# A change to a kernel

A Trainium2 kernel in Tile. Each change is traced through the code before it is run; then its result is given, and at the end why.

## The inputs

From the reference program:

~~~python
D_MODEL = 1024
BATCH = 1
SEQ = 1024
DEPTH = 2
N_META = 16
NORM_EPS = 1e-6
SSM_D_INNER = 2 * D_MODEL
SSM_HEAD_DIM = 64
SSM_HEADS = SSM_D_INNER // SSM_HEAD_DIM
SSM_GROUPS = 4
SSM_HEADS_PER_GROUP = SSM_HEADS // SSM_GROUPS
SSM_STATE = 128
SSM_CONV = 4
SSM_CHUNK = 256
SSM_CONV_DIM = SSM_D_INNER + 2 * SSM_GROUPS * SSM_STATE
SSM_IN_DIM = SSM_D_INNER + SSM_CONV_DIM + SSM_HEADS
SB_HEAD_DIM = 64
SB_HEADS = D_MODEL // SB_HEAD_DIM
SB_WIDTH = SB_HEADS * SB_HEAD_DIM
SB_Q_BLOCK = 128
D_FF = 256 * ((8 * D_MODEL // 3 + 255) // 256)
FFN_CONV = 3
kernel_name = 'hybrid_ssd_stickbreaking_yoco'
_drawn_inputs = setup_inputs
def setup_inputs(seed: int = 0) -> dict:
    key = jax.random.key(seed)
    ks = jax.random.split(key, 32)
    n_a = DEPTH // 2
    n_b = DEPTH - n_a
    f32 = jnp.float32
    def nrm(k, shape, scale):
        return jax.random.normal(k, shape, f32) * scale
    def gain(k, shape):
        return 1.0 + 0.02 * jax.random.normal(k, shape, f32)
    dt0 = jnp.exp(jax.random.uniform(ks[6], (n_a, SSM_HEADS), f32, np.log(1e-3), np.log(1e-1)))
    dt_bias = dt0 + jnp.log(-jnp.expm1(-dt0))
    return {
        'x': jax.random.normal(ks[0], (BATCH, SEQ, D_MODEL), f32),
        'meta_tokens': nrm(ks[1], (N_META, D_MODEL), 1.0),
        'ssd_norm': gain(ks[2], (n_a, D_MODEL)),
        'ssd_w_in': nrm(ks[3], (n_a, D_MODEL, SSM_IN_DIM), D_MODEL ** -0.5),
        'ssd_conv_w': nrm(ks[4], (n_a, SSM_CONV, SSM_CONV_DIM), SSM_CONV ** -0.5),
        'ssd_conv_b': nrm(ks[5], (n_a, SSM_CONV_DIM), 0.02),
        'ssd_dt_bias': dt_bias,
        'ssd_a_log': jnp.log(jax.random.uniform(ks[7], (n_a, SSM_HEADS), f32, 1.0, 16.0)),
        'ssd_d_skip': jax.random.uniform(ks[8], (n_a, SSM_HEADS), f32, 0.5, 1.5),
        'ssd_gate_norm': gain(ks[9], (n_a, SSM_D_INNER)),
        'ssd_w_out': nrm(ks[10], (n_a, SSM_D_INNER, D_MODEL), SSM_D_INNER ** -0.5),
        'kv_norm': gain(ks[11], (D_MODEL,)),
        'w_kv': nrm(ks[12], (D_MODEL, 2 * SB_WIDTH), D_MODEL ** -0.5),
        'sb_norm': gain(ks[13], (n_b, D_MODEL)),
        'sb_w_q': nrm(ks[14], (n_b, D_MODEL, SB_WIDTH), D_MODEL ** -0.5),
        'sb_w_o': nrm(ks[15], (n_b, SB_WIDTH, D_MODEL), SB_WIDTH ** -0.5),
        'ffn_norm': gain(ks[16], (DEPTH, D_MODEL)),
        'ffn_w_up': nrm(ks[17], (DEPTH, D_MODEL, 2 * D_FF), D_MODEL ** -0.5),
        'ffn_conv_w': nrm(ks[18], (DEPTH, FFN_CONV, 2 * D_FF), FFN_CONV ** -0.5),
        'ffn_conv_b': nrm(ks[19], (DEPTH, 2 * D_FF), 0.02),
        'ffn_w_down': nrm(ks[20], (DEPTH, D_FF, D_MODEL), D_FF ** -0.5),
        'final_norm': gain(ks[21], (D_MODEL,)),
    }
def setup_inputs(seed=0):
    import zlib
    import numpy as np
    out = dict(_drawn_inputs(seed))
    spreads = {}
    factors = {'ssd_gate_norm': 3.409,
     'kv_norm': 6.223,
     'sb_norm': 8.0,
     'ffn_norm': 3.678,
     'ffn_conv_b': 3.706,
     'final_norm': 2.754}
    for name, (base, spread) in spreads.items():
        noise = np.random.default_rng([zlib.crc32(name.encode()), seed]).standard_normal(out[name].shape)
        drawn = base * np.exp(spread * noise) if base else spread * noise
        out[name] = jnp.asarray(drawn.astype(out[name].dtype))
    for name, factor in factors.items():
        out[name] = (out[name] * factor).astype(out[name].dtype)
    return out
~~~

## The kernel

This version passes the check below.

~~~python
from contextlib import ExitStack
import concourse.bass as bass
import concourse.tile as tile
from concourse import mybir
from concourse._compat import with_exitstack
F32 = mybir.dt.float32
F32R = mybir.dt.float32r
AF = mybir.ActivationFunctionType
ALU = mybir.AluOpType
P = 128
D = 1024
KD = D // P
META = 16
SEQ = 1024
L = META + SEQ
EPS = 1e-6
CB = 116
CH = [(c * CB, min(CB, L - c * CB)) for c in range(9)]
TT = [(0, 348), (348, 348), (696, 344)]
TW = 352
HALO = 4
GROUPS = 4
GH = 8
HEADS = GROUPS * GH
DI = 2048
ST = 128
FF = 2816
KF = FF // P
PAIRS = 8
SCALE = 0.125
_PAR = {}
_n = 0
for _name, _w in (
    ("ssd_norm", KD), ("ffn_norm0", KD), ("ffn_norm1", KD), ("kv_norm", KD), ("sb_norm", KD), ("final_norm", KD),
    ("gate_norm", 16), ("ssd_conv_b", 24), ("ssd_conv_w", 24 * 4),
    ("ffn_conv_b0", 44), ("ffn_conv_b1", 44), ("ffn_conv_w0", 44 * 3), ("ffn_conv_w1", 44 * 3),
):
    _PAR[_name] = (_n, _w)
    _n += _w
NPAR = _n
class Trunk:
    def __init__(self, ctx, tc, a):
        self.tc, self.nc, self.a = tc, tc.nc, a
        nc = self.nc
        self.cp = ctx.enter_context(tc.tile_pool(name="cp", bufs=1))
        self.tp = ctx.enter_context(tc.tile_pool(name="tp", bufs=84))
        self.up = ctx.enter_context(tc.tile_pool(name="up", bufs=8))
        self.wp = ctx.enter_context(tc.tile_pool(name="wp", bufs=3))
        self.mp = ctx.enter_context(tc.tile_pool(name="mp", bufs=4, space=bass.MemoryType.PSUM))
        self.sp = ctx.enter_context(tc.tile_pool(name="sp", bufs=4, space=bass.MemoryType.PSUM))
        self.dp = ctx.enter_context(tc.tile_pool(name="dp", bufs=1, space=bass.MemoryType.DRAM))
        self.n = 0
        self.consts()
    def nm(self, s):
        self.n += 1
        return f"{s}_{self.n}"
    def T(self, s, dt=F32):
        return self.tp.tile([P, TW], dt, tag="T", name=self.nm(s))
    def tmp(self, s):
        return self.up.tile([P, TW], F32, tag="U", name=self.nm(s))
    def mm(self, s="mm"):
        return self.mp.tile([P, 512], F32, tag="mm", name=self.nm(s))
    def sm(self, s="sm"):
        return self.sp.tile([P, 512], F32, tag="sm", name=self.nm(s))
    def par(self, name, i=0, w=1):
        o, _ = _PAR[name]
        return self.params[:, o + i : o + i + w]
    def consts(self):
        nc, cp = self.nc, self.cp
        self.params = cp.tile([P, NPAR], F32, tag="params", name="params")
        nc.gpsimd.dma_start(self.params, self.a["params"])
        self.ident = cp.tile([P, P], F32, tag="ident", name="ident")
        nc.gpsimd.memset(self.ident, 0.0)
        nc.gpsimd.affine_select(out=self.ident, in_=self.ident, compare_op=ALU.not_equal, fill=1.0, base=0,
                                pattern=[[-1, P]], channel_multiplier=1)
        self.mean_d = cp.tile([P, P], F32, tag="mean_d", name="mean_d")
        nc.vector.memset(self.mean_d, 1.0 / D)
        self.mean_g = cp.tile([P, P], F32, tag="mean_g", name="mean_g")
        nc.vector.memset(self.mean_g, GROUPS / DI)
        self.one = cp.tile([P, 1], F32, tag="one", name="one")
        nc.vector.memset(self.one, 1.0)
        self.zero = cp.tile([P, HALO], F32, tag="zero", name="zero")
        nc.vector.memset(self.zero, 0.0)
        self.past = cp.tile([P, CB], F32, tag="past", name="past")
        nc.gpsimd.memset(self.past, 1.0)
        nc.gpsimd.affine_select(out=self.past, in_=self.past, compare_op=ALU.is_ge, fill=0.0, base=0,
                                pattern=[[1, CB]], channel_multiplier=-1)
        self.seen = cp.tile([P, CB], F32, tag="seen", name="seen")
        nc.gpsimd.memset(self.seen, 1.0)
        nc.gpsimd.affine_select(out=self.seen, in_=self.seen, compare_op=ALU.is_gt, fill=0.0, base=0,
                                pattern=[[-1, CB]], channel_multiplier=1)
        self.unseen = cp.tile([P, CB], F32, tag="unseen", name="unseen")
        nc.gpsimd.memset(self.unseen, 0.0)
        nc.gpsimd.affine_select(out=self.unseen, in_=self.unseen, compare_op=ALU.is_gt, fill=1.0, base=0,
                                pattern=[[-1, CB]], channel_multiplier=1)
    def load_w(self, src, n, gain=None, pool=None, tags=("wh", "wl"), bufs=None):
        nc = self.nc
        pool = pool or self.wp
        w32 = self.wp.tile([P, 1024], F32, tag="w32", name=self.nm("w32"))
        nc.sync.dma_start(w32[:, :n], src)
        if gain is not None:
            v = w32[:, :n].rearrange("p (k c) -> p k c", k=KD)
            g = gain.unsqueeze(2).to_broadcast([P, KD, n // KD])
            nc.gpsimd.tensor_tensor(v, v, g, op=ALU.mult)
        wh = pool.tile([P, 1024], F32R, tag=tags[0], name=self.nm("wh"))
        wl = pool.tile([P, 1024], F32R, tag=tags[1], name=self.nm("wl"))
        nc.scalar.activation(wh[:, :n], w32[:, :n], AF.Copy)
        nc.gpsimd.tensor_tensor(wl[:, :n], w32[:, :n], wh[:, :n].bitcast(F32), op=ALU.subtract)
        return wh, wl
    def mm3(self, out, wh, wl, uh, ul, first, last):
        mm = self.nc.tensor.matmul
        mm(out, wh, uh, start=first, stop=False)
        mm(out, wh, ul, start=False, stop=False)
        mm(out, wl, uh, start=False, stop=last)
    def split(self, t, n, s):
        nc = self.nc
        hi, lo = self.T(s + "h", F32R), self.T(s + "l", F32R)
        nc.scalar.activation(hi[:, :n], t[:, :n], AF.Copy)
        nc.vector.tensor_tensor(lo[:, :n], t[:, :n], hi[:, :n].bitcast(F32), op=ALU.subtract)
        return hi, lo
    def rstd(self, acc, n, mean):
        nc = self.nc
        ps = self.sm("ms")
        nc.tensor.matmul(ps[:, :n], mean, acc[:, :n], start=True, stop=True)
        y, b = self.tmp("y"), acc
        nc.scalar.activation(y[:, :n], ps[:, :n], AF.Ln)
        nc.scalar.activation(y[:, :n], y[:, :n], AF.Exp, scale=-0.5)
        nc.vector.tensor_tensor(b[:, :n], y[:, :n], y[:, :n], op=ALU.mult)
        nc.vector.tensor_tensor(b[:, :n], b[:, :n], ps[:, :n], op=ALU.mult)
        nc.vector.tensor_scalar(b[:, :n], b[:, :n], -0.5, 1.5, op0=ALU.mult, op1=ALU.add)
        nc.vector.tensor_tensor(y[:, :n], y[:, :n], b[:, :n], op=ALU.mult)
        return y
    def square_sum(self, tiles, n, width):
        nc = self.nc
        acc = None
        for i, t in enumerate(tiles):
            q = self.tmp("sq")
            nc.scalar.activation(q[:, :n], t[:, :n], AF.Square)
            if i == 0:
                acc = q
            elif i == 1:
                nc.vector.scalar_tensor_tensor(acc[:, :n], acc[:, :n], EPS * width / P, q[:, :n], op0=ALU.add, op1=ALU.add)
            else:
                nc.vector.tensor_tensor(acc[:, :n], acc[:, :n], q[:, :n], op=ALU.add)
        return acc
    def norm(self, h, j, gain, prev, halo=True):
        nc = self.nc
        n = TT[j][1]
        r = self.rstd(self.square_sum([h[k][j] for k in range(KD)], n, D), n, self.mean_d)
        out = []
        for k in range(KD):
            u = self.tmp("u")
            if gain is None:
                nc.vector.tensor_tensor(u[:, :n], h[k][j][:, :n], r[:, :n], op=ALU.mult)
            else:
                nc.vector.scalar_tensor_tensor(u[:, :n], h[k][j][:, :n], self.par(gain, k), r[:, :n], op0=ALU.mult, op1=ALU.mult)
            hi, lo = self.T("uh", F32R), self.T("ul", F32R)
            if halo:
                for t, i in ((hi, 0), (lo, 1)):
                    src = self.zero if j == 0 else prev[k][i][:, TT[j - 1][1] : TT[j - 1][1] + HALO].bitcast(F32)
                    nc.scalar.activation(t[:, :HALO], src, AF.Copy)
            nc.scalar.activation(hi[:, HALO : HALO + n], u[:, :n], AF.Copy)
            nc.vector.tensor_tensor(lo[:, HALO : HALO + n], u[:, :n], hi[:, HALO : HALO + n].bitcast(F32), op=ALU.subtract)
            out.append((hi, lo))
        return out
    def project(self, w, u, j, halo, m=P, kb=KD):
        n = TT[j][1]
        ps = self.mm()
        o, e = HALO - halo, HALO + n
        for k in range(kb):
            hi, lo = u[j][k]
            self.mm3(ps[:m, : halo + n], w[0][:, k * m : k * m + m], w[1][:, k * m : k * m + m], hi[:, o:e], lo[:, o:e], k == 0, k == kb - 1)
        return ps
    def conv(self, ps, out, n, taps, halo, wcol, bcol):
        nc = self.nc
        o = halo - taps + 1
        nc.scalar.activation(out, ps[:, o : o + n], AF.Identity, scale=wcol(0), bias=bcol)
        for i in range(1, taps):
            nc.vector.scalar_tensor_tensor(out, ps[:, o + i : o + i + n], wcol(i), out, op0=ALU.mult, op1=ALU.add)
    def load_x(self, pool):
        nc, a = self.nc, self.a
        h = [[None] * 3 for _ in range(KD)]
        for j in range(3):
            xs = []
            for c in range(3 * j, 3 * j + 3):
                t0, n = CH[c]
                xt = pool.tile([P, 1024], F32, tag="D", name=self.nm("xin"))
                if c == 0:
                    nc.sync.dma_start(xt[:META, :], a["meta"])
                    nc.scalar.dma_start(xt[META:n, :], a["x"][: n - META, :])
                else:
                    (nc.sync if c % 2 else nc.scalar).dma_start(xt[:n, :], a["x"][t0 - META : t0 - META + n, :])
                xs.append(xt)
            for k in range(KD):
                ps = self.mm("xT")
                for i in range(3):
                    n = CH[3 * j + i][1]
                    nc.tensor.transpose(ps[:, i * CB : i * CB + n], xs[i][:n, k * P : k * P + P], self.ident[:n, :n])
                t = self.T("h")
                n = TT[j][1]
                if k % 2:
                    nc.scalar.activation(t[:, :n], ps[:, :n], AF.Copy)
                else:
                    nc.vector.tensor_copy(t[:, :n], ps[:, :n])
                h[k][j] = t
        return h
    def spill(self, tiles, name, js=range(3)):
        d = self.dp.tile([len(tiles), P, L], F32, tag=name, name=name)
        for j in js:
            self.spill_tile(tiles, d, j)
        return d
    def spill_tile(self, tiles, d, j):
        t0, n = TT[j]
        for k in range(len(tiles)):
            self.nc.gpsimd.dma_start(d[k, :, t0 : t0 + n], tiles[k][j][:, :n])
    def fetch(self, d, k, j, s):
        t0, n = TT[j]
        t = self.T(s)
        self.nc.sync.dma_start(t[:, :n], d[k, :, t0 : t0 + n])
        return t
    def accumulate(self, h, f, j, w, ks):
        n = TT[j][1]
        ps = self.mm("acc")
        for i, (wt, (hi, lo)) in enumerate(ks):
            wh, wl = w(i, f)
            self.mm3(ps[:, :n], wh, wl, hi[:, :n], lo[:, :n], i == 0, i == len(ks) - 1)
        self.nc.vector.tensor_tensor(h[f][j][:, :n], h[f][j][:, :n], ps[:, :n], op=ALU.add)
    def dt_rows(self, u, pool):
        nc, cp, a = self.nc, self.cp, self.a
        H = HEADS
        w = self.load_w(a["w_dt"], KD * H)
        def row(s):
            return pool.tile([P, 1044], F32, tag=s, name=self.nm(s), bufs=1)
        v, e, s, q = row("rv"), row("re"), row("rs"), row("rq")
        for j in range(3):
            t0, n = TT[j]
            ps = self.project(w, u, j, 0, m=H)
            nc.scalar.activation(v[:H, t0 : t0 + n], ps[:H, :n], AF.Identity, bias=self.dtb)
        R = slice(0, H), slice(0, L)
        tt, stt, ts = nc.vector.tensor_tensor, nc.vector.scalar_tensor_tensor, nc.vector.tensor_scalar
        stt(e[R], v[R], -1.0, v[R], op0=ALU.mult, op1=ALU.min)
        nc.scalar.activation(e[R], e[R], AF.Exp)
        ts(q[R], e[R], 2.0, None, op0=ALU.add)
        nc.vector.reciprocal(q[R], q[R])
        tt(s[R], e[R], q[R], op=ALU.mult)
        tt(e[R], s[R], s[R], op=ALU.mult)
        ts(q[R], e[R], 1.0 / 17.0, None, op0=ALU.mult)
        for c in (15, 13, 11, 9, 7, 5, 3):
            stt(q[R], q[R], 1.0 / c, e[R], op0=ALU.add, op1=ALU.mult)
        stt(q[R], q[R], 1.0, s[R], op0=ALU.add, op1=ALU.mult)
        ts(q[R], q[R], 2.0, None, op0=ALU.mult)
        stt(v[R], v[R], 0.0, q[R], op0=ALU.max, op1=ALU.add)
        ts(e[R], v[R], self.aneg, None, op0=ALU.mult)
        nc.gpsimd.memset(q[R], 1.0)
        nc.gpsimd.memset(q[:H, 0:L:CB], 0.0)
        nc.vector.tensor_tensor_scan(s[R], q[R], e[R], 0.0, ALU.mult, ALU.add)
        nc.scalar.activation(e[R], s[R], AF.Exp)
        nb = 8 * CB
        end = s[:H, CB - 1 : nb : CB].unsqueeze(2).to_broadcast([H, 8, CB])
        tt(q[:H, :nb].rearrange("h (c l) -> h c l", c=8), end, s[:H, :nb].rearrange("h (c l) -> h c l", c=8), op=ALU.subtract)
        nt = L - nb
        tt(q[:H, nb:L], s[:H, L - 1 : L].to_broadcast([H, nt]), s[:H, nb:L], op=ALU.subtract)
        nc.scalar.activation(q[R], q[R], AF.Exp)
        last = pool.tile([H, 8], F32, tag="rlast", name="rlast", bufs=1)
        nc.vector.tensor_copy(last, e[:H, CB - 1 : nb : CB])
        self.acs_d = self.dp.tile([H, L], F32, tag="acs_d", name="acs_d")
        self.ea_d = self.dp.tile([H, L], F32, tag="ea_d", name="ea_d")
        cd_d = self.dp.tile([H, 8], F32, tag="cd_d", name="cd_d")
        nc.gpsimd.dma_start(self.acs_d, s[R])
        nc.gpsimd.dma_start(self.ea_d, e[R])
        nc.gpsimd.dma_start(cd_d, last)
        self.cd = cp.tile([P, H, 8], F32, tag="cd", name="cd")
        nc.gpsimd.dma_start(self.cd, cd_d.unsqueeze(0).to_broadcast([P, H, 8]))
        self.cols = cp.tile([P, 9, 3, H], F32, tag="cols", name="cols")
        for c, (t0, n) in enumerate(CH):
            ps = self.sm("cols")
            for i, src in enumerate((v, s, q)):
                nc.tensor.transpose(ps[:n, i * H : i * H + H], src[:H, t0 : t0 + n], self.ident[:H, :H])
            nc.vector.tensor_copy(self.cols[:n, c].rearrange("p i h -> p (i h)"), ps[:n, : 3 * H])
    def in_block(self, u, col, cv):
        nc = self.nc
        w = self.load_w(self.a["w_in"][col // P], D)
        out = []
        for j in range(3):
            n = TT[j][1]
            ps = self.project(w, u, j, HALO)
            t = self.T("xbc")
            self.conv(ps, t[:, :n], n, 4, HALO, lambda i: self.par("ssd_conv_w", cv * 4 + i), self.par("ssd_conv_b", cv))
            nc.scalar.activation(t[:, :n], t[:, :n], AF.Silu)
            out.append(t)
        return out
    def in_group(self, u, g):
        x = [self.in_block(u, DI + (4 * g + q) * P, 4 * g + q) for q in range(4)]
        b = self.in_block(u, 2 * DI + g * P, 16 + g)
        c = self.in_block(u, 2 * DI + (GROUPS + g) * P, 20 + g)
        return x, b, c
    def ssd(self, g, x, bt, ct, pool):
        nc = self.nc
        h0 = GH * g
        tt = nc.vector.tensor_tensor
        state = None
        for c, (t0, n) in enumerate(CH):
            j, o = c // 3, (c % 3) * CB
            e = o + n
            dk = pool.tile([P, 1024], F32, tag="D", name=self.nm("D"))
            dk = dk[:n, : GH * n].rearrange("p (h l) -> p h l", h=GH)
            nc.sync.dma_start(dk, self.acs_d[h0 : h0 + GH, t0 : t0 + n].unsqueeze(0).to_broadcast([n, GH, n]))
            acs = self.cols[:n, c, 1, h0 : h0 + GH]
            nc.gpsimd.tensor_tensor(dk, dk, acs.unsqueeze(2).to_broadcast([n, GH, n]), op=ALU.subtract)
            nc.vector.tensor_scalar(dk, dk, 0.0, None, op0=ALU.min)
            nc.scalar.activation(dk, dk, AF.Exp)
            pcb = self.sm("cb")
            nc.tensor.matmul(pcb[:n, :n], bt[j][:, o:e], ct[j][:, o:e], start=True, stop=True)
            cbm = pool.tile([P, CB], F32, tag="cbm", name=self.nm("cbm"), bufs=2)
            tt(cbm[:n, :n], pcb[:n, :n], self.past[:n, :n], op=ALU.mult)
            tt(dk, dk, cbm[:n, :n].unsqueeze(1).to_broadcast([n, GH, n]), op=ALU.mult)
            if c:
                ce = pool.tile([P, GH * CB], F32, tag="E", name=self.nm("E"), bufs=2)
                ce = ce[:, : GH * n].rearrange("p (h l) -> p h l", h=GH)
                nc.sync.dma_start(ce, self.ea_d[h0 : h0 + GH, t0 : t0 + n].unsqueeze(0).to_broadcast([P, GH, n]))
                nc.gpsimd.tensor_tensor(ce, ce, ct[j][:, o:e].unsqueeze(1).to_broadcast([P, GH, n]), op=ALU.mult)
            px = self.sm("px")
            for q in range(4):
                nc.tensor.transpose(px[:n, q * P : q * P + P], x[q][j][:, o:e], self.ident)
            px = px[:n].rearrange("p (h d) -> p h d", h=GH)
            xdt = pool.tile([P, GH, 64], F32, tag="xdt", name=self.nm("xdt"), bufs=2)
            tt(xdt[:n], px, self.cols[:n, c, 0, h0 : h0 + GH].unsqueeze(2).to_broadcast([n, GH, 64]), op=ALU.mult)
            py = self.sm("y")
            for i in range(GH):
                q, r = i // 2, 64 * (i % 2)
                y = py[r : r + 64, q * CB : q * CB + n]
                nc.tensor.matmul(y, xdt[:n, i, :], dk[:, i, :], start=True, stop=c == 0)
                if c:
                    nc.tensor.matmul(y, state[:, i, :], ce[:, i, :], start=False, stop=True)
            if c < 8:
                xde = pool.tile([P, GH, 64], F32, tag="xde", name=self.nm("xde"), bufs=2)
                nc.gpsimd.tensor_tensor(xde[:n], xdt[:n], self.cols[:n, c, 2, h0 : h0 + GH].unsqueeze(2).to_broadcast([n, GH, 64]), op=ALU.mult)
                pb = self.sm("pb")
                nc.tensor.transpose(pb[:n, :P], bt[j][:, o:e], self.ident)
                bk = pool.tile([P, P], F32, tag="bk", name=self.nm("bk"), bufs=2)
                nc.scalar.activation(bk[:n], pb[:n, :P], AF.Copy)
                ps = self.sm("S")
                nc.tensor.matmul(ps, bk[:n], xde[:n].rearrange("p h d -> p (h d)"), start=True, stop=True)
                new = pool.tile([P, GH, 64], F32, tag="state", name=self.nm("state"), bufs=2)
                psv = ps.rearrange("p (h d) -> p h d", h=GH)
                if c == 0:
                    nc.scalar.activation(new, psv, AF.Copy)
                else:
                    nc.gpsimd.tensor_tensor(new, state, self.cd[:, h0 : h0 + GH, c].unsqueeze(2).to_broadcast([P, GH, 64]), op=ALU.mult)
                    tt(new, new, psv, op=ALU.add)
                state = new
            for q in range(4):
                nc.vector.scalar_tensor_tensor(x[q][j][:, o:e], x[q][j][:, o:e], self.dskip[:, 4 * g + q : 4 * g + q + 1],
                                               py[:, q * CB : q * CB + n], op0=ALU.mult, op1=ALU.add)
    def gate(self, u, g, x):
        nc = self.nc
        tt = nc.vector.tensor_tensor
        acc = [None] * 3
        for q in range(4):
            w = self.load_w(self.a["w_in"][4 * g + q], D)
            for j in range(3):
                n = TT[j][1]
                ps = self.project(w, u, j, 0)
                z = self.tmp("z")
                nc.scalar.activation(z[:, :n], ps[:, :n], AF.Silu)
                xq = x[q][j]
                tt(xq[:, :n], xq[:, :n], z[:, :n], op=ALU.mult)
                nc.scalar.activation(z[:, :n], xq[:, :n], AF.Square)
                if q == 0:
                    acc[j] = z
                elif q == 1:
                    nc.vector.scalar_tensor_tensor(acc[j][:, :n], acc[j][:, :n], EPS * (DI // GROUPS) / P, z[:, :n], op0=ALU.add, op1=ALU.add)
                else:
                    tt(acc[j][:, :n], acc[j][:, :n], z[:, :n], op=ALU.add)
        for j in range(3):
            n = TT[j][1]
            r = self.rstd(acc[j], n, self.mean_g)
            for q in range(4):
                nc.vector.scalar_tensor_tensor(x[q][j][:, :n], x[q][j][:, :n], self.par("gate_norm", 4 * g + q), r[:, :n], op0=ALU.mult, op1=ALU.mult)
    def mixer(self, pool, fpool):
        nc, cp, a = self.nc, self.cp, self.a
        self.dtb = cp.tile([HEADS, 1], F32, tag="dtb", name="dtb")
        nc.gpsimd.dma_start(self.dtb, a["dt_bias"])
        self.aneg = cp.tile([HEADS, 1], F32, tag="aneg", name="aneg")
        nc.gpsimd.dma_start(self.aneg, a["a_log"])
        nc.scalar.activation(self.aneg, self.aneg, AF.Exp)
        nc.vector.tensor_scalar(self.aneg, self.aneg, -1.0, None, op0=ALU.mult)
        self.dskip = cp.tile([P, 16], F32, tag="dskip", name="dskip")
        for i in range(2):
            nc.gpsimd.dma_start(self.dskip[64 * i : 64 * i + 64, :], a["d_skip"][i].unsqueeze(0).to_broadcast([64, 16]))
        with self.tc.tile_pool(name="start", bufs=3) as pool:
            h = self.load_x(pool)
            u = []
            for j in range(3):
                u.append(self.norm(h, j, "ssd_norm", u[-1] if j else None))
            hd = self.spill(h, "h0_d")
            self.dt_rows(u, pool)
        with self.tc.tile_pool(name="ssd", bufs=3) as pool:
            ys, yd = [None] * 4, [None] * 4
            xbc = self.in_group(u, 0)
            for g in range(GROUPS):
                self.ssd(g, *xbc, pool)
                ys[g] = xbc[0]
                if g < 3:
                    xbc = self.in_group(u, g + 1)
                self.gate(u, g, ys[g])
                if g < 2:
                    yd[g] = self.spill(ys[g], f"y{g}_d")
        return hd, ys, yd
    def out_proj(self, hd, ys, yd, fpool):
        a = self.a
        h = [[None] * 3 for _ in range(KD)]
        for g in range(3):
            ops = [[None] * 4 for _ in range(3)]
            for j in range(3):
                for q in range(4):
                    t = self.fetch(yd[g], q, j, "y") if yd[g] is not None else ys[g][q][j]
                    ops[j][q] = self.split(t, TT[j][1], "y")
            for f in range(KD):
                w = self.load_w(a["w_out_f"][g, f], 4 * P)
                for j in range(3):
                    if g == 0:
                        h[f][j] = self.fetch(hd, f, j, "h")
                    self.accumulate(h, f, j, lambda i, f: (w[0][:, i * P : i * P + P], w[1][:, i * P : i * P + P]),
                                    [(None, ops[j][q]) for q in range(4)])
        ops = [[self.split(ys[3][q][j], TT[j][1], "y") for q in range(4)] for j in range(3)]
        u = []
        for half in range(2):
            ws = [self.load_wd(a["w_out"][12 + 2 * half + i], fpool) for i in range(2)]
            for j in range(3):
                for f in range(KD):
                    self.accumulate(h, f, j, lambda i, f: (ws[i][0][:, f * P : f * P + P], ws[i][1][:, f * P : f * P + P]),
                                    [(None, ops[j][2 * half + i]) for i in range(2)])
                if half == 1:
                    u.append(self.norm(h, j, "ffn_norm0", u[-1] if j else None))
        return h, u
    def load_wd(self, src, fpool):
        return self.load_w(src, D, pool=fpool, tags=("wdh", "wdl"))
    def ffn(self, layer, h, u, fpool, after):
        nc, a = self.nc, self.a
        cw, cb = f"ffn_conv_w{layer}", f"ffn_conv_b{layer}"
        res = []
        for s in range(KF // 2):
            gv = []
            for b in (2 * s, 2 * s + 1):
                wg = self.load_w(a["w_up"][layer, b], D)
                wv = self.load_w(a["w_up"][layer, KF + b], D)
                tiles = []
                for j in range(3):
                    n = TT[j][1]
                    pg = self.project(wg, u, j, 2)
                    tg = self.tmp("g")
                    self.conv(pg, tg[:, :n], n, 3, 2, lambda i: self.par(cw, b * 3 + i), self.par(cb, b))
                    nc.scalar.activation(tg[:, :n], tg[:, :n], AF.Silu)
                    pv = self.project(wv, u, j, 2)
                    tv = self.tmp("v")
                    self.conv(pv, tv[:, :n], n, 3, 2, lambda i: self.par(cw, (KF + b) * 3 + i), self.par(cb, KF + b))
                    nc.vector.tensor_tensor(tg[:, :n], tg[:, :n], tv[:, :n], op=ALU.mult)
                    hi = self.T("gh", F32R)
                    lo = fpool.tile([P, TW], F32R, tag="gl", name=self.nm("gl"), bufs=8)
                    nc.scalar.activation(hi[:, :n], tg[:, :n], AF.Copy)
                    nc.vector.tensor_tensor(lo[:, :n], tg[:, :n], hi[:, :n].bitcast(F32), op=ALU.subtract)
                    tiles.append((hi, lo))
                gv.append(tiles)
            ws = [self.load_wd(a["w_down"][layer, 2 * s + i], fpool) for i in range(2)]
            for j in range(3):
                for f in range(KD):
                    self.accumulate(h, f, j, lambda i, f: (ws[i][0][:, f * P : f * P + P], ws[i][1][:, f * P : f * P + P]),
                                    [(None, gv[i][j]) for i in range(2)])
                if s == KF // 2 - 1:
                    res.append(after(j, res))
        return res
    def qkv(self, u, p, pool):
        nc, a = self.nc, self.a
        sub = ALU.subtract
        kv = self.par("kv_norm", 0, KD)
        w = self.load_w(a["w_kv"][p], D, gain=kv)
        ks = [[], []]
        for j in range(3):
            n = TT[j][1]
            ps = self.project(w, u, j, 0)
            for i in range(2):
                t = self.T("k", F32R)
                r, s = slice(64 * i, 64 * i + 64), slice(64 - 64 * i, 128 - 64 * i)
                nc.scalar.activation(t[r, :n], ps[r, :n], AF.Copy)
                nc.vector.tensor_tensor(t[s, :n], ps[r, :n], t[r, :n].bitcast(F32), op=sub)
                ks[i].append(t)
        w = self.load_w(a["w_q"][p], D, gain=self.par("sb_norm", 0, KD))
        q = []
        for j in range(3):
            n = TT[j][1]
            ps = self.project(w, u, j, 0)
            t = self.T("q")
            nc.scalar.activation(t[:, :n], ps[:, :n], AF.Copy)
            q.append(t)
        w = self.load_w(a["w_kv"][PAIRS + p], D, gain=kv)
        v = pool.tile([P, 9, P], F32, tag="v", name=self.nm("v"), bufs=2)
        for j in range(3):
            n = TT[j][1]
            ps = self.project(w, u, j, 0)
            t = self.tmp("v")
            nc.vector.tensor_copy(t[:, :n], ps[:, :n])
            pv = self.sm("pv")
            for i in range(3):
                c = 3 * j + i
                m = CH[c][1]
                nc.tensor.transpose(pv[:m, i * P : i * P + P], t[:, i * CB : i * CB + m], self.ident)
            if j < 2:
                nc.vector.tensor_copy(v[:CB, 3 * j : 3 * j + 3].rearrange("p c d -> p (c d)"), pv[:CB, : 3 * P])
            else:
                nc.vector.tensor_copy(v[:CB, 6:8].rearrange("p c d -> p (c d)"), pv[:CB, : 2 * P])
                nc.vector.tensor_copy(v[: CH[8][1], 8], pv[: CH[8][1], 2 * P : 3 * P])
        return ks, q, v
    def attend(self, ks, q, v, pool):
        nc = self.nc
        tt = nc.vector.tensor_tensor
        out = []
        for i, (t0, nt) in enumerate(CH):
            j, o = i // 3, (i % 3) * CB
            S = t0 + nt
            if i % 3 == 0:
                out.append(self.T("o"))
            wts = []
            for a in range(2):
                r = slice(64 * a, 64 * a + 64)
                qs = pool.tile([P, 2, CB], F32R, tag="qs", name=self.nm("qs"), bufs=4)
                qt = q[j][r, o : o + nt]
                nc.scalar.activation(qs[0:64, 0, :nt], qt, AF.Copy)
                nc.scalar.activation(qs[64:128, 0, :nt], qt, AF.Copy)
                tt(qs[0:64, 1, :nt], qt, qs[r, 0, :nt].bitcast(F32), op=ALU.subtract)
                tt(qs[64:128, 1, :nt], qt, qs[r, 0, :nt].bitcast(F32), op=ALU.subtract)
                kp = pool.tile([P, L + 1], F32, tag="kp", name=self.nm("kp"), bufs=2)
                bt = pool.tile([P, L], F32, tag="bt", name=self.nm("bt"), bufs=2)
                nc.gpsimd.memset(kp[:nt, S : S + 1], 1.0)
                for jj in range(j + 1):
                    s0 = TT[jj][0]
                    m = min(TT[jj][1], S - s0)
                    ps = self.mm("lg")
                    nc.tensor.matmul(ps[:nt, :m], qs[:, 0, :nt], ks[a][jj][:, :m], start=True, stop=False)
                    nc.tensor.matmul(ps[:nt, :m], qs[:, 1, :nt], ks[a][jj][:, :m], start=False, stop=True)
                    nc.scalar.activation(kp[:nt, s0 : s0 + m], ps[:nt, :m], AF.Sigmoid, scale=-SCALE)
                    nc.scalar.activation(bt[:nt, s0 : s0 + m], ps[:nt, :m], AF.Sigmoid, scale=SCALE)
                tt(kp[:nt, t0:S], kp[:nt, t0:S], self.unseen[:nt, :nt], op=ALU.max)
                tt(bt[:nt, t0:S], bt[:nt, t0:S], self.seen[:nt, :nt], op=ALU.min)
                rev = kp[:nt, 0:S][:, ::-1]
                nc.vector.tensor_tensor_scan(rev, rev, self.one[:nt].to_broadcast([nt, S]), 1.0, ALU.mult, ALU.mult)
                tt(bt[:nt, :S], bt[:nt, :S], kp[:nt, 1 : S + 1], op=ALU.mult)
                wts.append(bt)
            po = self.sm("po")
            for c0 in range(0, i + 1, 4):
                cs = range(c0, min(c0 + 4, i + 1))
                wt = []
                for a in range(2):
                    pt = self.sm("wT")
                    for c in cs:
                        s0, ns = CH[c]
                        nc.tensor.transpose(pt[:ns, (c - c0) * CB : (c - c0) * CB + nt], wts[a][:nt, s0 : s0 + ns], self.ident[:nt, :nt])
                    t = pool.tile([P, 4, CB], F32, tag="wt", name=self.nm("wt"), bufs=3)
                    ns = CH[cs[-1]][1] if len(cs) == 1 else CB
                    src = pt[:ns, : len(cs) * CB].rearrange("p (c t) -> p c t", t=CB)[:, :, :nt]
                    if a:
                        nc.vector.tensor_copy(t[:ns, : len(cs), :nt], src)
                    else:
                        nc.scalar.activation(t[:ns, : len(cs), :nt], src, AF.Copy)
                    wt.append(t)
                for c in cs:
                    ns = CH[c][1]
                    for a in range(2):
                        nc.tensor.matmul(po[64 * a : 64 * a + 64, :nt], v[:ns, c, 64 * a : 64 * a + 64], wt[a][:ns, c - c0, :nt],
                                         start=c == 0, stop=c == i)
            nc.scalar.activation(out[j][:, o : o + nt], po[:, :nt], AF.Copy)
        return out
    def attention(self, u, pool):
        outs = []
        cur = self.qkv(u, 0, pool)
        for p in range(PAIRS):
            outs.append(self.attend(*cur, pool))
            if p + 1 < PAIRS:
                cur = self.qkv(u, p + 1, pool)
        return outs
    def o_proj(self, hd, outs):
        a = self.a
        h = [[None] * 3 for _ in range(KD)]
        ops = [[None] * PAIRS for _ in range(3)]
        first = PAIRS - 2
        for p in range(first):
            for j in range(3):
                ops[j][p] = self.split(outs[p][j], TT[j][1], "o")
        for f in range(KD):
            w = self.load_w(a["w_o_f"][f], first * P)
            for j in range(3):
                h[f][j] = self.fetch(hd, f, j, "h")
                self.accumulate(h, f, j, lambda i, f: (w[0][:, i * P : i * P + P], w[1][:, i * P : i * P + P]),
                                [(None, ops[j][p]) for p in range(first)])
        for p in range(first, PAIRS):
            for j in range(3):
                ops[j][p] = self.split(outs[p][j], TT[j][1], "o")
        ws = [self.load_w(a["w_o"][first + i], D) for i in range(2)]
        u = []
        for j in range(3):
            for f in range(KD):
                self.accumulate(h, f, j, lambda i, f: (ws[i][0][:, f * P : f * P + P], ws[i][1][:, f * P : f * P + P]),
                                [(None, ops[j][first + i]) for i in range(2)])
            u.append(self.norm(h, j, "ffn_norm1", u[-1] if j else None))
        return h, u
    def finish(self, h, j):
        nc, out = self.nc, self.a["out"]
        n = TT[j][1]
        r = self.rstd(self.square_sum([h[k][j] for k in range(KD)], n, D), n, self.mean_d)
        for k in range(KD):
            t = h[k][j]
            nc.vector.scalar_tensor_tensor(t[:, :n], t[:, :n], self.par("final_norm", k), r[:, :n], op0=ALU.mult, op1=ALU.mult)
        for i in range(3):
            c = 3 * j + i
            t0, m = CH[c]
            y = self.wp.tile([P, 1024], F32, tag="w32", name=self.nm("y"))
            for b in range(2):
                ps = self.sm("fin")
                for k in range(4):
                    nc.tensor.transpose(ps[:m, k * P : k * P + P], h[4 * b + k][j][:, i * CB : i * CB + m], self.ident)
                if b:
                    nc.scalar.activation(y[:m, 512:], ps[:m], AF.Copy)
                else:
                    nc.vector.tensor_copy(y[:m, :512], ps[:m])
            s = META if c == 0 else 0
            nc.sync.dma_start(out[t0 + s - META : t0 + m - META, :], y[s:m, :])
    def run(self):
        tc = self.tc
        hd, ys, yd = self.mixer(None, None)
        with tc.tile_pool(name="ff0", bufs=3) as fpool:
            h, u = self.out_proj(hd, ys, yd, fpool)
            h1 = self.dp.tile([KD, P, L], F32, tag="h1_d", name="h1_d")
            def to_attention(j, res):
                u = self.norm(h, j, None, None, halo=False)
                self.spill_tile(h, h1, j)
                return u
            u = self.ffn(0, h, u, fpool, to_attention)
        with tc.tile_pool(name="att", bufs=2) as pool:
            outs = self.attention(u, pool)
        with tc.tile_pool(name="ff1", bufs=3) as fpool:
            h, u = self.o_proj(h1, outs)
            self.ffn(1, h, u, fpool, lambda j, res: self.finish(h, j))
@with_exitstack
def trunk_kernel(ctx: ExitStack, tc: tile.TileContext, a):
    Trunk(ctx, tc, a).run()
def _layout(i):
    import numpy as np
    def cols(v):
        return np.ascontiguousarray(v.reshape(-1, P).T)
    def conv(w):
        return np.ascontiguousarray(w.reshape(w.shape[0], -1, P).transpose(2, 1, 0)).reshape(P, -1)
    def blocks(w):
        k, f = w.shape
        return np.ascontiguousarray(w.reshape(k // P, P, f // P, P).transpose(2, 1, 0, 3)).reshape(f // P, P, -1)
    w_in = i["ssd_w_in"][0]
    w_out = i["ssd_w_out"][0]
    w_o = i["sb_w_o"][0]
    params = np.concatenate([
        cols(i["ssd_norm"][0]), cols(i["ffn_norm"][0]), cols(i["ffn_norm"][1]), cols(i["kv_norm"]), cols(i["sb_norm"][0]),
        cols(i["final_norm"]), cols(i["ssd_gate_norm"][0]), cols(i["ssd_conv_b"][0]), conv(i["ssd_conv_w"][0]),
        cols(i["ffn_conv_b"][0]), cols(i["ffn_conv_b"][1]), conv(i["ffn_conv_w"][0]), conv(i["ffn_conv_w"][1]),
    ], axis=1)
    c = np.ascontiguousarray
    return {
        "x": c(i["x"][0]),
        "meta": c(i["meta_tokens"]),
        "params": c(params),
        "w_in": blocks(w_in[:, : 2 * DI + 2 * GROUPS * ST]) if False else blocks(w_in[:, : w_in.shape[1] - HEADS]),
        "w_dt": c(w_in[:, -HEADS:].reshape(KD, P, HEADS).transpose(1, 0, 2)).reshape(P, -1),
        "dt_bias": c(i["ssd_dt_bias"][0][:, None]),
        "a_log": c(i["ssd_a_log"][0][:, None]),
        "d_skip": c(i["ssd_d_skip"][0].reshape(16, 2).T),
        "w_out_f": c(w_out[: 12 * P].reshape(3, 4, P, KD, P).transpose(0, 3, 2, 1, 4)).reshape(3, KD, P, -1),
        "w_out": c(w_out.reshape(16, P, D)),
        "w_kv": blocks(i["w_kv"]),
        "w_q": blocks(i["sb_w_q"][0]),
        "w_o_f": c(w_o[: 6 * P].reshape(6, P, KD, P).transpose(2, 1, 0, 3)).reshape(KD, P, -1),
        "w_o": c(w_o.reshape(8, P, D)),
        "w_up": c(np.stack([blocks(i["ffn_w_up"][0]), blocks(i["ffn_w_up"][1])])),
        "w_down": c(i["ffn_w_down"].reshape(2, KF, P, D)),
    }
def kernel(**inputs):
    import numpy as np
    import concourse.bacc as bacc
    from concourse.bass_utils import run_bass_kernel_spmd
    arrays = _layout({k: np.asarray(v) for k, v in inputs.items()})
    nc = bacc.Bacc("TRN2", target_bir_lowering=False, num_devices=1)
    a = {k: nc.dram_tensor(f"in_{k}", v.shape, mybir.dt.from_np(v.dtype), kind="ExternalInput").ap() for k, v in arrays.items()}
    a["out"] = nc.dram_tensor("out_0", (SEQ, D), F32, kind="ExternalOutput").ap()
    with tile.TileContext(nc) as tc:
        trunk_kernel(tc, a)
    r = run_bass_kernel_spmd(nc, [{f"in_{k}": v for k, v in arrays.items()}], core_ids=[0])
    return r.results[0]["out_0"].reshape(1, SEQ, D)
~~~

## The check

Each version is built for the chip and then run in the instruction-level simulator with its race detector on. The run must end, and the outputs must be finite and agree with the reference within bounds. A version can fail by a data race, a semaphore race, a deadlock, NaN or inf, wrong values, a read of memory that it has not written, or a refusal by the build. The simulator fills memory that was never written with NaN and refuses most reads of bytes that still belong to an earlier tile. Tile gives a tile its slot at its first write; tiles of one tag take their slots in the order in which the code first writes them, while other ready work may be reordered; a deadlock over slots is found when the kernel is built.

## Change 1, to the kernel above

~~~diff
--- before.py
+++ after.py
@@ -85,14 +85,6 @@
         nc.gpsimd.memset(self.past, 1.0)
         nc.gpsimd.affine_select(out=self.past, in_=self.past, compare_op=ALU.is_ge, fill=0.0, base=0,
                                 pattern=[[1, CB]], channel_multiplier=-1)
-        self.seen = cp.tile([P, CB], F32, tag="seen", name="seen")
-        nc.gpsimd.memset(self.seen, 1.0)
-        nc.gpsimd.affine_select(out=self.seen, in_=self.seen, compare_op=ALU.is_gt, fill=0.0, base=0,
-                                pattern=[[-1, CB]], channel_multiplier=1)
-        self.unseen = cp.tile([P, CB], F32, tag="unseen", name="unseen")
-        nc.gpsimd.memset(self.unseen, 0.0)
-        nc.gpsimd.affine_select(out=self.unseen, in_=self.unseen, compare_op=ALU.is_gt, fill=1.0, base=0,
-                                pattern=[[-1, CB]], channel_multiplier=1)
     def load_w(self, src, n, gain=None, pool=None, tags=("wh", "wl"), bufs=None):
         nc = self.nc
         pool = pool or self.wp
@@ -511,81 +503,94 @@
                 nc.vector.tensor_copy(v[:CB, 6:8].rearrange("p c d -> p (c d)"), pv[:CB, : 2 * P])
                 nc.vector.tensor_copy(v[: CH[8][1], 8], pv[: CH[8][1], 2 * P : 3 * P])
         return ks, q, v
-    def attend(self, ks, q, v, pool):
+    def attend(self, p, ks, q, v, pool, od):
         nc = self.nc
         tt = nc.vector.tensor_tensor
-        out = []
+        qd = o = None
         for i, (t0, nt) in enumerate(CH):
-            j, o = i // 3, (i % 3) * CB
+            j, c0 = i // 3, (i % 3) * CB
             S = t0 + nt
             if i % 3 == 0:
-                out.append(self.T("o"))
-            wts = []
-            for a in range(2):
-                r = slice(64 * a, 64 * a + 64)
-                qs = pool.tile([P, 2, CB], F32R, tag="qs", name=self.nm("qs"), bufs=4)
-                qt = q[j][r, o : o + nt]
-                nc.scalar.activation(qs[0:64, 0, :nt], qt, AF.Copy)
-                nc.scalar.activation(qs[64:128, 0, :nt], qt, AF.Copy)
-                tt(qs[0:64, 1, :nt], qt, qs[r, 0, :nt].bitcast(F32), op=ALU.subtract)
-                tt(qs[64:128, 1, :nt], qt, qs[r, 0, :nt].bitcast(F32), op=ALU.subtract)
-                kp = pool.tile([P, L + 1], F32, tag="kp", name=self.nm("kp"), bufs=2)
-                bt = pool.tile([P, L], F32, tag="bt", name=self.nm("bt"), bufs=2)
-                nc.gpsimd.memset(kp[:nt, S : S + 1], 1.0)
-                for jj in range(j + 1):
-                    s0 = TT[jj][0]
-                    m = min(TT[jj][1], S - s0)
-                    ps = self.mm("lg")
-                    nc.tensor.matmul(ps[:nt, :m], qs[:, 0, :nt], ks[a][jj][:, :m], start=True, stop=False)
-                    nc.tensor.matmul(ps[:nt, :m], qs[:, 1, :nt], ks[a][jj][:, :m], start=False, stop=True)
-                    nc.scalar.activation(kp[:nt, s0 : s0 + m], ps[:nt, :m], AF.Sigmoid, scale=-SCALE)
-                    nc.scalar.activation(bt[:nt, s0 : s0 + m], ps[:nt, :m], AF.Sigmoid, scale=SCALE)
-                tt(kp[:nt, t0:S], kp[:nt, t0:S], self.unseen[:nt, :nt], op=ALU.max)
-                tt(bt[:nt, t0:S], bt[:nt, t0:S], self.seen[:nt, :nt], op=ALU.min)
-                rev = kp[:nt, 0:S][:, ::-1]
-                nc.vector.tensor_tensor_scan(rev, rev, self.one[:nt].to_broadcast([nt, S]), 1.0, ALU.mult, ALU.mult)
-                tt(bt[:nt, :S], bt[:nt, :S], kp[:nt, 1 : S + 1], op=ALU.mult)
-                wts.append(bt)
+                o = self.T("o")
+                qd = self.stack(q[j], TT[j][1])
             po = self.sm("po")
-            for c0 in range(0, i + 1, 4):
-                cs = range(c0, min(c0 + 4, i + 1))
+            prev = [None, None]
+            for jj in range(j, -1, -1):
+                s0 = TT[jj][0]
+                m = min(TT[jj][1], S - s0)
+                blocks = range(3 * jj, min(3 * jj + 3, i + 1))
                 wt = []
                 for a in range(2):
+                    ps = self.mm("lg")
+                    for x in range(2):
+                        nc.tensor.matmul(ps[:nt, :m], qd[a][x][:, c0 : c0 + nt], ks[a][jj][:, :m], start=x == 0, stop=x == 1)
+                    kp = pool.tile([P, TW], F32, tag="kp", name=self.nm("kp"), bufs=7)
+                    bt = pool.tile([P, TW], F32, tag="bt", name=self.nm("bt"), bufs=7)
+                    nc.scalar.activation(kp[:nt, :m], ps[:nt, :m], AF.Sigmoid, scale=-SCALE)
+                    nc.scalar.activation(bt[:nt, :m], ps[:nt, :m], AF.Sigmoid, scale=SCALE)
+                    if jj == j:
+                        for t, fill in ((kp, 1.0), (bt, 0.0)):
+                            nc.gpsimd.affine_select(out=t[:nt, c0 : c0 + nt], in_=t[:nt, c0 : c0 + nt], compare_op=ALU.is_gt, fill=fill,
+                                                    base=0, pattern=[[-1, nt]], channel_multiplier=1)
+                        nc.gpsimd.memset(kp[:nt, m : m + 1], 1.0)
+                        init = 1.0
+                    else:
+                        nc.gpsimd.tensor_copy(kp[:nt, m : m + 1], prev[a][:nt, 0:1])
+                        init = prev[a][:nt, 0:1]
+                    rev = kp[:nt, :m][:, ::-1]
+                    nc.vector.tensor_tensor_scan(rev, rev, self.one[:nt].to_broadcast([nt, m]), init, ALU.mult, ALU.mult)
+                    tt(bt[:nt, :m], bt[:nt, :m], kp[:nt, 1 : m + 1], op=ALU.mult)
+                    prev[a] = kp
                     pt = self.sm("wT")
-                    for c in cs:
-                        s0, ns = CH[c]
-                        nc.tensor.transpose(pt[:ns, (c - c0) * CB : (c - c0) * CB + nt], wts[a][:nt, s0 : s0 + ns], self.ident[:nt, :nt])
-                    t = pool.tile([P, 4, CB], F32, tag="wt", name=self.nm("wt"), bufs=3)
-                    ns = CH[cs[-1]][1] if len(cs) == 1 else CB
-                    src = pt[:ns, : len(cs) * CB].rearrange("p (c t) -> p c t", t=CB)[:, :, :nt]
-                    if a:
-                        nc.vector.tensor_copy(t[:ns, : len(cs), :nt], src)
-                    else:
-                        nc.scalar.activation(t[:ns, : len(cs), :nt], src, AF.Copy)
+                    for x, c in enumerate(blocks):
+                        ns = CH[c][1]
+                        nc.tensor.transpose(pt[:ns, x * CB : x * CB + nt], bt[:nt, x * CB : x * CB + ns], self.ident[:nt, :nt])
+                    t = pool.tile([P, 3, CB], F32, tag="wt", name=self.nm("wt"), bufs=4)
+                    spans = [(0, len(blocks), CB)] if CH[blocks[-1]][1] == CB else [(0, 2, CB), (2, 3, CH[8][1])]
+                    for x, y, ns in spans:
+                        src = pt[:ns, : 3 * CB].rearrange("p (c t) -> p c t", t=CB)[:, x:y, :nt]
+                        if a:
+                            nc.vector.tensor_copy(t[:ns, x:y, :nt], src)
+                        else:
+                            nc.scalar.activation(t[:ns, x:y, :nt], src, AF.Copy)
                     wt.append(t)
-                for c in cs:
+                for x, c in enumerate(blocks):
                     ns = CH[c][1]
                     for a in range(2):
-                        nc.tensor.matmul(po[64 * a : 64 * a + 64, :nt], v[:ns, c, 64 * a : 64 * a + 64], wt[a][:ns, c - c0, :nt],
-                                         start=c == 0, stop=c == i)
-            nc.scalar.activation(out[j][:, o : o + nt], po[:, :nt], AF.Copy)
+                        nc.tensor.matmul(po[64 * a : 64 * a + 64, :nt], v[:ns, c, 64 * a : 64 * a + 64], wt[a][:ns, x, :nt],
+                                         start=jj == j and x == 0, stop=jj == 0 and c == blocks[-1])
+            nc.scalar.activation(o[:, c0 : c0 + nt], po[:, :nt], AF.Copy)
+            if i % 3 == 2:
+                nc.gpsimd.dma_start(od[p, :, TT[j][0] : S], o[:, : TT[j][1]])
+    def stack(self, q, n):
+        nc = self.nc
+        out = []
+        for a in range(2):
+            r = slice(64 * a, 64 * a + 64)
+            hi, lo = self.T("qh", F32R), self.T("ql", F32R)
+            for h in (slice(0, 64), slice(64, 128)):
+                nc.scalar.activation(hi[h, :n], q[r, :n], AF.Copy)
+                nc.vector.tensor_tensor(lo[h, :n], q[r, :n], hi[r, :n].bitcast(F32), op=ALU.subtract)
+            out.append((hi, lo))
         return out
     def attention(self, u, pool):
-        outs = []
+        od = self.dp.tile([PAIRS, P, L], F32, tag="o_d", name="o_d")
         cur = self.qkv(u, 0, pool)
         for p in range(PAIRS):
-            outs.append(self.attend(*cur, pool))
+            self.attend(p, *cur, pool, od)
             if p + 1 < PAIRS:
                 cur = self.qkv(u, p + 1, pool)
-        return outs
-    def o_proj(self, hd, outs):
+        return od
+    def o_proj(self, hd, od):
         a = self.a
         h = [[None] * 3 for _ in range(KD)]
         ops = [[None] * PAIRS for _ in range(3)]
         first = PAIRS - 2
+        def operand(p, j):
+            ops[j][p] = self.split(self.fetch(od, p, j, "o"), TT[j][1], "o")
         for p in range(first):
             for j in range(3):
-                ops[j][p] = self.split(outs[p][j], TT[j][1], "o")
+                operand(p, j)
         for f in range(KD):
             w = self.load_w(a["w_o_f"][f], first * P)
             for j in range(3):
@@ -594,7 +599,7 @@
                                 [(None, ops[j][p]) for p in range(first)])
         for p in range(first, PAIRS):
             for j in range(3):
-                ops[j][p] = self.split(outs[p][j], TT[j][1], "o")
+                operand(p, j)
         ws = [self.load_w(a["w_o"][first + i], D) for i in range(2)]
         u = []
         for j in range(3):
@@ -636,9 +641,9 @@
                 return u
             u = self.ffn(0, h, u, fpool, to_attention)
         with tc.tile_pool(name="att", bufs=2) as pool:
-            outs = self.attention(u, pool)
+            od = self.attention(u, pool)
         with tc.tile_pool(name="ff1", bufs=3) as fpool:
-            h, u = self.o_proj(h1, outs)
+            h, u = self.o_proj(h1, od)
             self.ffn(1, h, u, fpool, lambda j, res: self.finish(h, j))
 @with_exitstack
 def trunk_kernel(ctx: ExitStack, tc: tile.TileContext, a):
~~~

### Trace

**1. Hunks in order.**
- a. `consts`: drops `seen` and `unseen`; both were read only in the old `attend`.
- b. `attend`: key tiles are walked backwards (`jj = j..0`). `kp`, `bt` become `[P, TW]` with bufs 7, `wt` becomes `[P,3,CB]` with bufs 4. Masks use GpSimd `affine_select`. The scan carries through `prev[a][:nt,0:1]`. `po` (tag sm) stays open across the `jj` loop. `o` is spilled to DRAM `od`.
- c. New `stack`: four T tiles (`qh`, `ql` per head) per `j`.
- d. `attention` allocates `od`. `o_proj` fetches from it. `run` renames.

**2. `stack`, operand legality.** The line is `tensor_tensor(lo[h,:n], q[r,:n], hi[r,:n].bitcast(F32))`. Both SBUF inputs start at partition 64·a, so they share a start partition. The Trainium skill, VectorE: DVE Perf Modes, says the refusal applies when the inputs' start partitions differ; only the output moves here. `q` is a T tile in SBUF. The activation copies 64 partitions from `r` to `h`, starting at 0 or 64.

**3. `stack`, who writes `hi[r]` before it is read?** The loop is `for h in (slice(0,64), slice(64,128))`, with the copy and the subtract interleaved.
- a=0, r=0:64. Trip h=0:64 writes `hi[0:64]`, then the subtract reads `hi[0:64]`: written. Trip h=64:128 writes `hi[64:128]` and reads `hi[0:64]`: written.
- a=1, r=64:128. Trip h=0:64 writes `hi[0:64,:n]` only. The next line reads `hi[64:128,:n]` to produce `lo[0:64]`. The write `activation(hi[64:128,:n], ...)` belongs to the second trip, which is later in the code.

The old code issued both copies (`qs[0:64,0]`, `qs[64:128,0]`) before either subtract. That ordering is gone.

**4. Can the scheduler move the second copy ahead?** Dependencies follow the traced order. The subtract of trip one reads `hi[64:128]`, and the copy of trip two writes it afterwards. That is a write-after-read edge, so the copy is held behind the read and not hoisted. The tile has its slot, because `hi[0:64]` was written first. Partitions 64–127 of that slot were never written under the name `qh`. Tag T has 84 slots, cycled through the mixer, `out_proj` and the first FFN by far more than 84 tiles of 128 partitions. The bytes therefore still belong to an earlier tile, and the simulator refuses such a read. This first happens at p=0, i=0, a=1, n=348, on every schedule. Were the read allowed, `lo[0:64]` for head 1 would be q minus stale data, which feeds the logits through `qd[1][1]`.

**5. Could the build stop earlier: T slots?** In attention the live tiles are `u` 8·3·2=48, `ks` 6, `q` 3, `o` 1 and `qd` 4, giving 62. The next `qkv` adds 9 (71), and the next `stack` plus `o` add 5 (76). This is under 84. The old code held up to 24 `o` tiles, which are now released after the spill. In `o_proj`: 36 split tiles for six pairs, 24 `h`, transient fetches, then 12 more, by which time the first 36 are released. The norm's 48 follow as before, with 24 `h` and 12 operands making 84 at most. The operands of `j` free after that `j`'s accumulates, and the same count held before the change, where `outs` were likewise consumed by `split`. No slot cycle forms here.

**6. PSUM slots.** Tag sm has 4 banks. `po` is first written after both `pt` of the first `jj`. Those `pt` are released by the copies into `wt`, which need no `po`. Later trips hold `po` plus at most two `pt`, three of four banks. Tag mm: each `ps` is released after two sigmoids. `kp` live count: `prev[0]`, `prev[1]` and the new one, under 7. `wt`: two per `jj`, 4 slots. No deadlock arises.

**7. SBUF size of pool att.** Old: `qs` 4·928, `kp` 2·4164, `bt` 2·4160, `wt` 3·1856, about 25.9 KB. New: `kp` and `bt` 14·1408=19712, `wt` 4·1392=5568, total 25280 bytes. `seen` and `unseen` free a further 928 bytes. The footprint shrinks.

**8. Indices by hand.**
- i=0: j=0, c0=0, S=116, m=116, blocks 0..0. The mask covers columns 0:116, and `kp[:,116]` is set to 1.
- i=4: j=1, c0=116, S=580. jj=1: s0=348, m=232, blocks 3,4, mask 116:232, which ends at m. jj=0: m=348, blocks 0..2, `kp[:,348]` inside TW=352.
- i=8: nt=112, c0=232, S=1040. jj=2: m=344, blocks 6,7,8 with `CH[8][1]`=112, so spans are (0,2,116) and (2,3,112). The transposes write `pt[:116]` for x=0,1 and `pt[:112]` for x=2, and the spans read exactly those. `qd` columns 232:344 lie within n=344.

Every read of `pt`, `kp[:nt,1:m+1]` and `bt` is covered by a write.

**9. Mask and carry.** `affine_select` with `is_gt`, pattern −1, multiplier 1 keeps the input where partition − column > 0 and fills elsewhere: `kp` gets 1, `bt` gets 0. This matches the old max with `unseen` and min with `seen`. The operands are SBUF, legal for GpSimd. After the reversed scan, `kp[:,0]` is the product over this tile and all later tiles. It serves as the next `init` and as column m, which is the correct exclusive product. The pointer `init` and both scan inputs start at partition 0.

**10. `po` accumulation.** `start` is set at jj=j, x=0 for each a. Head 0 writes partitions 0–63 and head 1 writes 64–127. The Trainium skill, PSUM — Partial Sum Buffer, says the bits are cleared per bank and quadrant, so the two groups are independent. The transposes in between land in other live tiles, hence other banks. `stop` falls on jj=0's last block. The sum covers blocks 0..i once each.

**11. Spill and fetch.** At i=2, 5, 8, S is 348, 696, 1040, so `od[p,:,TT[j][0]:S]` has width 348, 348, 344, equal to `TT[j][1]`. All three column ranges of `o` are written by then. `fetch(od,p,j)` reads the same range of a pool tile, whose order Tile tracks.

**12. Weighing.** Steps 5–7 give no ground for a build refusal or a slot deadlock. A residual risk is the build's handling of the pointer `init`, which the printed lines do not decide. The fault of steps 3–4 is certain on every schedule and is met at the first `stack` call, before any logits of head 1. The forecast is a refused read of `hi[64:128,:348]`, bytes not yet written by that tile and still belonging to an earlier T tile.

Verdict before the run: it reads memory that it has not written, or goes out of bounds (chance of passing: 3 in 100).

### Result

The version read memory that it had not written, or went out of bounds.

~~~text
RuntimeError: Attempt to read data for sbuf tensor qh_2418_16058 (id: 1559) accessed memory that's potentially conflicting with
  - h_1019_6752 (line 58, id: 691)
~~~

## Trying a fix

Step 3 found this: for a=1 the first subtract of `stack` reads `hi[64:128]` before the second copy writes it. The message's `qh_2418_16058` is that `hi`; its slot still holds bytes of `h_1019_6752`, an earlier T tile. Both copies must precede both subtracts, as in the old code.

~~~diff
--- before.py
+++ after.py
@@ -571,4 +571,5 @@
             for h in (slice(0, 64), slice(64, 128)):
                 nc.scalar.activation(hi[h, :n], q[r, :n], AF.Copy)
+            for h in (slice(0, 64), slice(64, 128)):
                 nc.vector.tensor_tensor(lo[h, :n], q[r, :n], hi[r, :n].bitcast(F32), op=ALU.subtract)
             out.append((hi, lo))
~~~

With the copies in their own loop, both halves of `hi` are written before either subtract reads `hi[r]`, so Tile orders each read after its write. No tile or byte is added: attention still peaks at about 76 of 84 T slots. The hidden risks are the pointer `init` of the backward scan and the new PSUM and slot order, which steps 6 to 10 support. A pass is likely. Chance of passing: 89 in 100.

The patched version passed the check.

The pass confirms the cause and shows that no further fault stopped the check; on a chip the patched version was not run. The patch cures the fault and gives up no part of the change: Tile puts no data edge between a subtract and a copy into the half it does not read. "Both copies must precede both subtracts" is too strict: only the copy into `hi[r]` must. The printed code shows no other such place.

## Why change 1 failed

The rule comes from the check: most reads of bytes that still belong to an earlier tile are refused, this subtract's among them, and a slot given at a tile's first write does not make its other partitions written. The copies into `qs[0:64, 0]` and `qs[64:128, 0]`, both ahead of the subtracts, protected these lines before.

By the code a chip would be harmed too (not run): stale data would enter head 1's logits.

The trace in hindsight. Steps 3 and 4 decided it.

Step 5 holds: 62, 71 and 76 are right, and so are the 24 `o` tiles of the old code. "The same count held before the change" was asserted, not counted, but it is true: by the code the norm in `o_proj` has at most 48 + 24 + 12 = 84 in both versions. Step 7 holds too: `v` is the same in both versions, so 25280 against 25928 stands.

The patched version's pass settles the pointer `init`, slots and space for the build, which step 12 had left partly open. No second fault showed.

To carry over. When writes to parts of a tile and reads of that tile share one loop, run each trip by hand and check that every part read, here `hi[r]`, has been written by an earlier line, and not merely that the trip has written some part, here `hi[h]`.
